# A change to a kernel

A Trainium2 kernel in raw Bass. Each change is traced through the code before it is run; then its result is given, and at the end why.

## The inputs

From the reference program:

~~~python
D_MODEL = 1024
BATCH = 1
SEQ = 512
DEPTH = 2
N_MIXERS = 2
N_RET_LAYERS = (DEPTH + 1) // 2
N_CONV_LAYERS = DEPTH // 2
RET_HEADS = 4
RET_DK = 256
RET_DV = 512
RET_QK = RET_HEADS * RET_DK
RET_V = RET_HEADS * RET_DV
RET_IN = 2 * RET_QK + 2 * RET_V
RET_CHUNK = 128
ROPE_BASE = 10000.0
CONV_WIDTH = 31
MOE_GROUPS = 4
MOE_EXPERTS_PER_GROUP = 8
MOE_EXPERTS = MOE_GROUPS * MOE_EXPERTS_PER_GROUP
MOE_TOPK = 2
MOE_FF = 512
MOE_BLOCK = 128
NORM_EPS = 1e-6
kernel_name = "hybrid_retention_conformer_hmoe"
_drawn_inputs = setup_inputs
def setup_inputs(seed: int = 0) -> dict:
    key = jax.random.key(seed)
    ks = iter(jax.random.split(key, 32))
    D = D_MODEL
    f32 = jnp.float32
    def nrm(shape, scale):
        return jax.random.normal(next(ks), shape, f32) * scale
    x = jax.random.normal(next(ks), (BATCH, SEQ, D), f32)
    offs = jax.random.randint(next(ks), (BATCH, 1), 0, 1024, dtype=jnp.int32)
    positions = (jnp.arange(SEQ, dtype=jnp.int32)[None, :] + offs).astype(jnp.int32)
    return {
        "x": x,
        "positions": positions,
        "norm_mix_g": 1.0 + nrm((DEPTH, D), 0.01),
        "norm_ffn_g": 1.0 + nrm((DEPTH, D), 0.01),
        "ret_w_in": nrm((N_RET_LAYERS, D, RET_IN), D ** -0.5),
        "ret_head_g": 1.0 + nrm((N_RET_LAYERS, RET_V), 0.01),
        "ret_w_out": nrm((N_RET_LAYERS, RET_V, D), RET_V ** -0.5),
        "conv_w_pw1": nrm((N_CONV_LAYERS, D, 2 * D), D ** -0.5),
        "conv_b_pw1": nrm((N_CONV_LAYERS, 2 * D), 0.01),
        "conv_w_dw": nrm((N_CONV_LAYERS, CONV_WIDTH, D), CONV_WIDTH ** -0.5),
        "conv_b_dw": nrm((N_CONV_LAYERS, D), 0.01),
        "conv_ln_g": 1.0 + nrm((N_CONV_LAYERS, D), 0.01),
        "conv_ln_b": nrm((N_CONV_LAYERS, D), 0.01),
        "conv_w_pw2": nrm((N_CONV_LAYERS, D, D), D ** -0.5),
        "conv_b_pw2": nrm((N_CONV_LAYERS, D), 0.01),
        "moe_w_rg": nrm((DEPTH, D, MOE_GROUPS), D ** -0.5),
        "moe_b_rg": nrm((DEPTH, MOE_GROUPS), 0.01),
        "moe_w_re": nrm((DEPTH, D, MOE_EXPERTS), D ** -0.5),
        "moe_b_re": nrm((DEPTH, MOE_EXPERTS), 0.01),
        "moe_w_gate": nrm((DEPTH, MOE_EXPERTS, D, MOE_FF), D ** -0.5),
        "moe_w_up": nrm((DEPTH, MOE_EXPERTS, D, MOE_FF), D ** -0.5),
        "moe_w_down": nrm((DEPTH, MOE_EXPERTS, MOE_FF, D), MOE_FF ** -0.5),
        "final_norm_g": 1.0 + nrm((D,), 0.01),
    }
def setup_inputs(seed=0):
    import zlib
    import numpy as np
    out = dict(_drawn_inputs(seed))
    spreads = {}
    factors = {'ret_head_g': 12.794,
     'conv_b_pw1': 3.908,
     'conv_b_dw': 3.539,
     'conv_ln_g': 33.315,
     'conv_ln_b': 32.31,
     'conv_b_pw2': 21.432,
     'moe_b_rg': 15.118,
     'final_norm_g': 32.057,
     'norm_ffn_g': 5.572,
     'moe_b_re': 4.593}
    for name, (base, spread) in spreads.items():
        noise = np.random.default_rng([zlib.crc32(name.encode()), seed]).standard_normal(out[name].shape)
        drawn = base * np.exp(spread * noise) if base else spread * noise
        out[name] = jnp.asarray(drawn.astype(out[name].dtype))
    for name, factor in factors.items():
        out[name] = (out[name] * factor).astype(out[name].dtype)
    return out
~~~

## The kernel

This version passes the check below. Parts that the changes do not touch are left out, as marked.

~~~python
from contextlib import ExitStack
import numpy as np
import concourse.bass as bass
from concourse import mybir
ALU = mybir.AluOpType
ACT = mybir.ActivationFunctionType
F32 = mybir.dt.float32
F32R = mybir.dt.float32r
I32 = mybir.dt.int32
U32 = mybir.dt.uint32
AX = mybir.AxisListType.X
P = 128
S = 512
D = 1024
NT = S // P
KT = D // P
HEADS, DK, DV = 4, 256, 512
QK, RV = HEADS * DK, HEADS * DV
WIDTH = 31
PAD = WIDTH - 1
NG, NPG = 4, 8
NE = NG * NPG
FF = 512
NL = 2
EPS = 1e-6
BLK = 32
QW = D // 4
GRP = 8
NBLK = 72
BIG = 1.0e6
FAR = 1.0e30
SLOT = 4096
NSLOT = 6
NWT = 4
TILES = 8
C_ID, C_TRI, C_ONE, C_IOTA, C_MOD = 0, 128, 256, 384, 456
C_INV, C_QOFF, C_REV4, C_REV32, C_A = 584, 585, 586, 590, 622
C_EYE, NCONST = 630, 662
G_MIX, G_FFN, G_HEAD, B_PW1, B_DW, LN_G, LN_B, W_DW = 0, 16, 32, 48, 64, 72, 80, 88
NPAR = W_DW + KT * WIDTH
DEPTH = 3
LOOPED = NE // DEPTH * DEPTH
ROUNDS = 2
HELD = (15, 13)
DIAGS = 16
TWO_PI = 6.283185307179586
PI = 3.1415925
ROUND = 12582912.0
TURN = (6.28125, 0.0019350051879882812, 3.0199159819567e-07)
class Link:
    def __init__(self, eng, sem):
        self.eng, self.sem, self.n = eng, sem, 0
    def sent(self, ins):
        ins.then_inc(self.sem, 1)
        self.n = self.n + 1
    def wait(self):
        self.eng.wait_ge(self.sem, self.n)
    def done(self, ins):
        self.sent(ins)
        self.wait()
def program(nc, x_in, pos_in, const_in, decay_in, par_in, w_qk, w_v, w_g, w_out, w_pw1, w_pw2, b_pw2,
            w_router, b_router, w_gu0, w_gu1, w_down, g_final, tok_in, out):
    with ExitStack() as ctx:
        def sb(name, shape, dt=F32):
            return ctx.enter_context(nc.sbuf_tensor(name, shape, dt))
        def sem(name):
            return ctx.enter_context(nc.semaphore(name))
        def sems(name, n):
            return [sem(f"{name}{i}") for i in range(n)]
        def next_tensor():
            return -(-nc.sbuf_base // 32) * 32
        ps = ctx.enter_context(nc.psum_tensor("ps", [P, 8, 512], F32))
# ... lines 73 to 76 left out
        hT = sb("hT", [P, KT, S])
# ... lines 78 to 82 left out
        area_c = sb("area_c", [P, 6144])
        trig_at = next_tensor()
        trig = sb("trig", [P, 2, S])
        const = sb("const", [P, NCONST])
        par = sb("par", [P, NPAR])
        wr = sb("wr", [P, NL, KT, NG + NE])
# ... lines 89 to 95 left out
        coef = sb("coef", [P, 3, 8])
        wts_hi = sb("wts_hi", [P, 8], F32R)
        wts = sb("wts", [P, 8])
        pos = sb("pos", [P, 2 * NT])
# ... lines 100 to 106 left out
        def over(name, shape, under, words):
            return nc.alloc_sbuf_tensor_at(name, shape, F32R, offset=under + 4 * words)
# ... lines 109 to 114 left out
        route_at = 4096
        onehot_r = over("onehot_r", [P, (NT * 2 + 1) * NE], area_c_at, route_at + 1152)
        slot_hot_r = over("slot_hot_r", [P, 8, P], trig_at, 0)
        block_hot_r = over("block_hot_r", [P, 3, 8, NBLK], area_c_at, route_at)
# ... lines 119 to 121 left out
        ident = const[:, C_ID:C_ID + P]
# ... lines 123 to 137 left out
        uT = area_b[:, :].rearrange("p (c s) -> p c s", c=KT)
        qT = area_c[:, 0:1024].rearrange("p (d s) -> p d s", d=2)
        kT = area_c[:, 1024:2048].rearrange("p (d s) -> p d s", d=2)
        tmp = area_c[:, 2048:4096].rearrange("p (d s) -> p d s", d=4)
        ang, turns, low, wrap = (tmp[:, n, :] for n in range(4))
        sin, cos = trig[:, 0, :], trig[:, 1, :]
        decay = area_c[:, 4096:6144].rearrange("p (h s) -> p h s", h=HEADS)
        z = area_c[:, 0:4096].rearrange("p (c s) -> p c s", c=KT)
        sig = area_c[:, 4096:5120].rearrange("p (b s) -> p b s", b=2)
        ln_root, ln_scale = sig[:, 0, :], sig[:, 1, :]
        z_sum = area_c[:, 5120:5632]
        held = [z[:, 4:8, :], ring[:, 2, 0:2048].rearrange("p (c s) -> p c s", c=4)]
        z_squares = area_a[:, :].rearrange("p (c s) -> p c s", c=KT)
        room = area_c[:, route_at:route_at + 2048]
        logitsT = area_c[0:NG + NE, route_at:route_at + S]
        logits = room[:, 512:656].rearrange("p (i e) -> p i e", i=NT)
        le = room[:, 656:784].rearrange("p (i e) -> p i e", i=NT)
        eq = room[:, 784:912].rearrange("p (i e) -> p i e", i=NT)
        block_hot = room[:, 1152:1728].rearrange("p (j b) -> p j b", j=8)
        work = room[:, 0:256].rearrange("p (j e) -> p j e", j=8)
        group_hot = room[:, 1768:1784].rearrange("p (i g) -> p i g", i=NT)
        pick, best, second, gate = (room[:, 1784 + 4 * n:1788 + 4 * n] for n in range(4))
        rank, base = room[:, 1800:1808], room[:, 1808:1816]
        ranki, blki = room[:, 1816:1824].bitcast(I32), room[:, 1824:1832].bitcast(I32)
        count, blocks, upto = room[:, 1832:1864].bitcast(I32), room[:, 1864:1896], room[:, 1896:1928]
        places = [ring[:, n, :] for n in range(NSLOT)] + \
            [area_c[:, 0:SLOT], area_b[:, 0:SLOT], hT[:, :, :].rearrange("p k s -> p (k s)")]
        gfin = bias_2[:, :]
        tok_number = trig[:, 0, :]
        slot_loaded = sems("slot_loaded", 3 * DEPTH)
        x_loaded = sems("x_loaded", NT)
        const_loaded = sem("const_loaded")
        decay_loaded = sem("decay_loaded")
        par_loaded = sem("par_loaded")
# ... lines 172 to 196 left out
        sig_ready, u_ready, z_ready, mean_mm, centred, squared, var_mm, lnroot_ready, zn_ready, \
            zh_ready, pw2_mm, x2_added, pad_zero, dve_conv = (
                sem(n) for n in ("sig_ready", "u_ready", "z_ready", "mean_mm", "centred", "squared", "var_mm",
                                 "lnroot_ready", "zn_ready", "zh_ready", "pw2_mm", "x2_added", "pad_zero",
                                 "dve_conv"))
        def both(name):
            return sems(name, NL)
        wts_ready, rstd_ready, logitT_ready, logitT_mm, logit_mm, exp_arg, exp_ready, onehot_ready, rank_mm, cum_ready, spread_ready, idx_mm, idx_ready = (
            both(n) for n in ("wts_ready", "rstd_ready", "logitT_ready", "logitT_mm", "logit_mm", "exp_arg", "exp_ready", "onehot_ready", "rank_mm", "cum_ready",
                              "spread_ready", "idx_mm", "idx_ready"))
        hot_step, rows_known, pick_mm, staged = (both(n) for n in ("hot_step", "rows_known", "pick_mm", "staged"))
        tok_loaded, slot_known, tok_hot, y_split, y_rounded, first_mm, second_mm, added = (
            both(n) for n in ("tok_loaded", "slot_known", "tok_hot", "y_split", "y_rounded", "first_mm", "second_mm", "added"))
        gu_half = both("gu_half")
        t1_mm, hgT_ready, gu_mm, silu_ready, act_ready, t2_mm, aT_ready, y_mm = (
            both(n) for n in ("t1_mm", "hgT_ready", "gu_mm", "silu_ready", "act_ready", "t2_mm", "aT_ready", "y_mm"))
        after_ret = [64, 64, 64, 64, 0, 0, 0, 0, 0]
        def expert_base(l, s):
            experts = len(range(s // 3, NE, DEPTH))
            return after_ret[s] + l * (16 * experts + in_conv[s])
        slots_of = [(0, 1, 2), (3, 4, 5), (6, 7, 8)]
        in_conv = [32, 32, 16, 16, 0, 0, 0, 0, 0]
        ret_tiles = HEADS * 4 * TILES
        pw1_tiles = 4 * TILES
        def diagonal(c, n):
            return diag[:, c, n, :] if n < DIAGS else diag_more[:, (n - DIAGS) * KT + c, :]
        def tile_column(output, k):
            return (k % 4) * D + (k // 4) * 512 if output else k * 512
# ... lines 225 to 227 left out
        def _(sp):
            def load_slot(s, w):
                sp.dma_start(places[s], w).then_inc(slot_loaded[s], 16)
            qk_all, v_all, g_all, o_all = (w.rearrange("h p c -> (h p) c") for w in (w_qk, w_v, w_g, w_out))
            sp.dma_start(const[:, :], const_in).then_inc(const_loaded, 16)
            for i in range(NT):
                sp.dma_start(x[:, i, :], x_in[i * P:(i + 1) * P, :]).then_inc(x_loaded[i], 16)
            load_slot(0, w_qk[0])
            sp.dma_start(area_b[:, 0:S].bitcast(I32), pos_in.partition_broadcast(P)).then_inc(pos_loaded, 16)
            load_slot(1, w_v[0])
            sp.dma_start(decay[:, :, :], decay_in.rearrange("h p s -> p h s")).then_inc(decay_loaded, 16)
            load_slot(2, w_g[0])
            sp.dma_start(wr[:, :, :, :], w_router).then_inc(router_loaded, 16)
            sp.dma_start(bias_2[:, :], b_pw2.partition_broadcast(P)).then_inc(router_loaded, 16)
            sp.dma_start(bias_r[:, :, :].rearrange("p l e -> p (l e)"), b_router.partition_broadcast(P)) \
# ... lines 243 to 253 left out
            def first_experts(l, tiles):
                sources = [(w_gu0, 0), (w_gu1, 0), (w_down, 0), (w_gu0, 1), (w_gu1, 1), (w_down, 1)]
                for s, (w, e) in enumerate(sources):
                    if s < 4:
                        sp.wait_ge(lo_ready, tiles[s])
                    elif s == 4:
                        sp.wait_ge(tile_used, NWT + tiles[4])
                    load_slot(s, w[l, e])
            first_experts(0, [ret_tiles - n * TILES for n in (3, 2, 1, 0, 0)])
            for l in range(NL):
# ... lines 264 to 272 left out
                sp.wait_ge(idx_mm[l], 1)
                sp.dma_start(tok_number, tok_in.partition_broadcast(P)).then_inc(tok_loaded[l], 16)
                if l == 1:
                    sp.dma_start(gfin, g_final.partition_broadcast(P)).then_inc(gfin_loaded, 16)
# ... lines 277 to 329 left out
        def _(pool):
            def split_lo(n, place, s, at):
                pool.wait_ge(hi_ready, n + 1)
                nc.gpsimd.tensor_tensor(w_lo[:, place, :], ring[:, s, at:at + 512],
                                        w_hi[:, place, :].bitcast(F32), ALU.subtract).then_inc(lo_ready, 1)
# ... lines 335 to 338 left out
            for l in range(NL):
                if l == 1:
                    for n in range(pw1_tiles + 2 * TILES):
                        if n == pw1_tiles + NWT:
                            pool.wait_ge(z_ready, 2)
                            nc.gpsimd.tensor_tensor(z_sum, z[:, 0, :], z[:, 1, :], ALU.add).then_inc(z_summed, 1)
                            for c in (2, 3):
                                pool.wait_ge(z_ready, c + 1)
                                pool.wait_ge(z_summed, c - 1)
                                nc.gpsimd.tensor_tensor(z_sum, z_sum, z[:, c, :], ALU.add).then_inc(z_summed, 1)
                        split_lo(ret_tiles + n, n % NWT, n // TILES % 4, tile_column(False, n % TILES))
                pool.wait_ge(idx_ready[l], 1)
                pool.wait_ge(tok_loaded[l], 16)
                total = pool.value_load(cum[0:1, NE:NE + 1], min_val=NE, max_val=NBLK - 1)
                with pool.Fori(0, total) as t:
                    pool.wait_ge(tok_hot[l], t + 1)
                    pool.nop(nofuse=True)
                    pool.tensor_copy(slot_now[:, :], slots[:, bass.ds(t, 1)]).then_inc(slot_known[l], 1)
                    pool.wait_ge(slot_known[l], t + 1)
                    pool.wait_ge(second_mm[l], t + 1)
                    pool.nop(nofuse=True)
                    nc.gpsimd.tensor_scalar(slot_tok[:, :], tok_number, slot_now[:, 0:1], None,
                                            ALU.is_equal).then_inc(tok_hot[l], 1)
        @block.scalar
        def _(act):
            link = Link(act, act_link)
            def norm_roots(n, x_ready):
                for i in range(NT):
                    x_ready(i)
                    link.done(nc.scalar.activation(xn[:, i, :], x[:, i, :], ACT.Square, accum_out=ss[:, i:i + 1]))
                    nc.scalar.activation(rt[:, i:i + 1], ss[:, i:i + 1], ACT.Sqrt, bias=eps,
                                         scale=1.0 / D).then_inc(root_ready, 1)
            def split_hi(n, place, s, at):
                act.wait_ge(tile_used, n + 1)
                nc.scalar.copy(w_hi[:, place, :], ring[:, s, at:at + 512]).then_inc(hi_ready, 1)
            def norm_hi(n, m, gain, tiles=range(KT)):
                for k in tiles:
                    act.wait_ge(hT_mm, KT * n + k + 1)
                    nc.scalar.activation(hT_hi[:, k, :], ps[:, k, :], ACT.Copy,
                                         scale=par[:, gain + k:gain + k + 1]).then_inc(hThi_ready, 1)
            def turned_x(n):
                for k in range(0, KT, 2):
                    act.wait_ge(hT_mm, KT * n + k + 1)
                    nc.scalar.copy(hT[:, k, :], ps[:, k, :]).then_inc(hT_even, 1)
            def expert_norm(l):
                act.wait_ge(rstd_ready[l], 1)
                for i in range(NT):
                    nc.scalar.activation(xn[:, i, :], x[:, i, :], ACT.Copy, scale=rstd[:, i:i + 1]) \
                        .then_inc(xn_ready, 1)
            def expert_blocks(l):
                act.wait_ge(exp_arg[l], 1)
                nc.scalar.activation(group_exp, group_exp, ACT.Exp).then_inc(exp_ready[l], 1)
                act.wait_ge(exp_arg[l], 2)
                nc.scalar.activation(expert_exp, expert_exp, ACT.Exp).then_inc(exp_ready[l], 1)
                act.wait_ge(cum_ready[l], 1)
                total = act.value_load(cum[0:1, NE:NE + 1], min_val=NE, max_val=NBLK - 1)
                act.wait_ge(idx_ready[l], 1)
                with act.Fori(0, total) as t:
                    act.wait_ge(gu_mm[l], t + 1)
                    nc.scalar.activation(sg_e[:, :], ps[:, 2, 0:P], ACT.Silu).then_inc(silu_ready[l], 1)
                    act.wait_ge(t2_mm[l], t + 1)
                    nc.scalar.copy(aT_e[:, :], ps[:, 3, 0:P]).then_inc(aT_ready[l], 1)
                    act.wait_ge(y_mm[l], t + 1)
                    act.wait_ge(second_mm[l], t + 1)
                    nc.scalar.activation(y_hi[:, :], ps[:, 3, P:P + QW], ACT.Copy,
                                         scale=slots[:, bass.ds(t + NBLK, 1)]).then_inc(y_rounded[l], 1)
            act.dma_start(par[:, :], par_in).then_inc(par_loaded, 16)
            act.wait_ge(par_loaded, 16)
            norm_hi(0, 0, G_MIX, range(0, KT // 2))
            for h in range(HEADS):
                A, B = banks_of[h % 2]
                def split(s, first, last):
                    for k in range(first, last):
                        split_hi(4 * TILES * h + (s * TILES + k), k % NWT, s, tile_column(s == 3, k))
# ... lines 413 to 417 left out
                if h == 0:
# ... lines 419 to 423 left out
                    link.wait()
                    nc.scalar.activation(x_rt, x_ss, ACT.Sqrt, bias=eps, scale=1.0 / D).then_inc(x_root_ready, 1)
                split(0, NWT, TILES)
                if h == 0:
# ... lines 428 to 446 left out
                for i in range(NT):
# ... lines 448 to 451 left out
                    nc.scalar.activation(rt[:, i:i + 1], ss[:, i:i + 1], ACT.Sqrt, bias=x_eps[:, i:i + 1],
                                         scale=1.0 / DV).then_inc(oroot_ready, 1)
                for f in range(NT):
                    act.wait_ge(tr_mm, 4 * h + (f + 1))
                    nc.scalar.activation(oT_hi[:, f, :], ps[:, A + f, :], ACT.Copy,
                                         scale=par[:, 4 * h + G_HEAD + f:4 * h + G_HEAD + f + 1]).then_inc(oT_ready, 1)
                split(3, NWT, TILES)
            turned_x(1)
# ... lines 460 to 462 left out
            def split_conv(first, last):
                for n in range(first, last):
                    if n % TILES == 0:
                        s = n // TILES % 4
                        act.wait_ge(slot_loaded[s], expert_base(1, s) - in_conv[s] + (16 if n < pw1_tiles else 32))
                    split_hi(ret_tiles + n, n % NWT, n // TILES % 4, tile_column(False, n % TILES))
# ... lines 469 to 491 left out
            act.wait_ge(var_mm, 1)
            nc.scalar.activation(ln_root, ps[:, 3, :], ACT.Sqrt, bias=eps, scale=1.0 / D).then_inc(lnroot_ready, 1)
            for k in range(KT):
                act.wait_ge(zn_ready, k + 1)
                nc.scalar.activation(z[:, k, :], z[:, k, :], ACT.Silu, bias=par[:, LN_B + k:LN_B + k + 1],
                                     scale=par[:, LN_G + k:LN_G + k + 1]).then_inc(zh_ready, 1)
                act.wait_ge(zh_ready, k + 1)
                nc.scalar.copy(hT_hi[:, k, :], z[:, k, :]).then_inc(hThi_ready, 1)
# ... lines 500 to 507 left out
        def _(pe):
            def turn_norm(n):
                for i in range(NT):
                    pe.wait_ge(xn_ready, 4 * (n - 1) + i + 1)
                    for k in range(KT):
                        last = nc.tensor.transpose(ps[:, k, i * P:(i + 1) * P], xn[:, i, k * P:(k + 1) * P], ident)
                        if i == NT - 1:
                            last.then_inc(hT_mm, 1)
            def turn_x(added, count):
                for k in range(KT):
                    for i in range(NT):
                        if k == 0:
                            pe.wait_ge(added, count - NT)
                        elif k == KT // 2:
                            pe.wait_ge(added, count - NT + i + 1)
                        last = nc.tensor.transpose(ps[:, k, i * P:(i + 1) * P], x[:, i, k * P:(k + 1) * P], ident)
                    last.then_inc(hT_mm, 1)
            def stay_awake(bank, times):
                for _ in range(times):
                    nc.tensor.matmul(ps[:, bank, :], ident, const[:, 0:512], start=True, stop=True)
            def three(at, lhs, rhs, start, stop):
                nc.tensor.matmul(at, lhs[0], rhs[0], start=start, stop=False)
                nc.tensor.matmul(at, lhs[0], rhs[1], start=False, stop=False)
                return nc.tensor.matmul(at, lhs[1], rhs[0], start=False, stop=stop)
            def product(number, bank, weights_stand, operand=None, begin=True, last=True, tiles=range(TILES),
                        split=None, turned=None, done=None):
                tokens = operand or (hT_hi, hT_lo)
# ... lines 535 to 555 left out
            def pick_rows(l, t):
                pe.wait_ge(rows_known[l], t + 1)
                if not (isinstance(t, int) and t == 0):
                    pe.wait_ge(staged[l], t)
                for i in range(NT):
                    for g in range(4):
                        last = nc.tensor.matmul(ps[32 * g:32 * g + 32, 0, 0:QW], block_rows[:, i, :],
                                                xn[:, i, g * QW:(g + 1) * QW],
                                                start=(i == 0), stop=(i == NT - 1), tile_position=(0, 32 * g))
                last.then_inc(pick_mm[l], 1)
            def turn_block(l, t):
                pe.wait_ge(staged[l], t + 1)
                for c in range(2):
                    last = nc.tensor.transpose(ps[:, 1, c * P:(c + 1) * P], hg[:, c * P:(c + 1) * P], ident)
                last.then_inc(t1_mm[l], 1)
            def route(l):
                for k in range(KT):
                    pe.wait_ge(hT_odd if k % 2 else hT_even, 4 * l + k // 2 + 1)
                    last = nc.tensor.matmul(ps[0:NG + NE, 0, :], wr[:, l, k, :], hT[:, k, :],
                                            start=(k == 0), stop=(k == KT - 1))
                last.then_inc(logitT_mm[l], 1)
                pe.wait_ge(logitT_ready[l], 1)
                for i in range(NT):
                    last = nc.tensor.transpose(ps[:, 1, i * 64:i * 64 + NG + NE], logitsT[:, i * P:(i + 1) * P],
                                               ident[0:NG + NE, 0:NG + NE])
                last.then_inc(logit_mm[l], 1)
                stay_awake(4, 6)
                pe.wait_ge(onehot_ready[l], 1)
                nc.tensor.matmul(ps[:, 5, 0:9 * NE], counting[:, 0, :], onehot_r[:, :], start=True, stop=False)
                for j in range(8):
                    last = nc.tensor.matmul(
                        ps[:, 5, (j + 1) * NE:9 * NE].rearrange("p (r e) -> p r e", e=NE), counting[:, 1, :],
                        onehot_r[:, j * NE:(j + 1) * NE].unsqueeze(1).to_broadcast([P, 8 - j, NE]),
                        start=False, stop=(j == 7))
                last.then_inc(rank_mm[l], 1)
                stay_awake(4, 4)
                for i in range(NT):
                    pe.wait_ge(xn_ready, 4 * (2 * l) + i + 1)
                pick_rows(l, 0)
                turn_block(l, 0)
                pe.wait_ge(spread_ready[l], 1)
                for j in range(8):
                    last = nc.tensor.matmul(ps[:, 7, 0:3 * NBLK].rearrange("p (q b) -> p q b", q=3), slot_hot_r[:, j, :],
                                            block_hot_r[:, :, j, :], start=(j == 0), stop=(j == 7))
                last.then_inc(idx_mm[l], 1)
            def put_rows(half, bank, done):
                for i in range(2):
                    cols = slice((2 * half + i) * P, (2 * half + i + 1) * P)
                    for n, part in enumerate((y_hi, y_lo)):
                        for g in range(4):
                            rows = slice(32 * g, 32 * g + 32)
                            last = nc.tensor.matmul(ps[:, bank + g, i * QW:(i + 1) * QW], slot_tok[rows, cols],
                                                    part[rows, :], start=(i == 0 and n == 0), stop=(i == 1 and n == 1),
                                                    tile_position=(32 * g, 0))
                last.then_inc(done, 1)
            def one_block(l, t, turn, s_gu0, s_gu1, s_down):
# ... lines 612 to 614 left out
                for n, (s, done) in enumerate(((s_gu0, gu_half), (s_gu1, gu_mm))):
# ... lines 616 to 623 left out
                    if n == 0:
                        pe.wait_ge(y_split[l], t + 1)
                        pe.wait_ge(tok_hot[l], t + 1)
                        pe.wait_ge(added[l], 4 * t + 4)
                        put_rows(0, 4, first_mm[l])
                pick_rows(l, t + 1)
                pe.wait_ge(act_ready[l], t + 1)
                nc.tensor.transpose(ps[:, 3, 0:P], a_e[:, :], ident).then_inc(t2_mm[l], 1)
                pe.wait_ge(added[l], 4 * t + 6)
                put_rows(1, 4, second_mm[l])
                turn_block(l, t + 1)
# ... lines 635 to 642 left out
            def experts(l):
# ... lines 644 to 658 left out
                total = pe.value_load(cum[0:1, NE:NE + 1], min_val=NE, max_val=NBLK - 1)
                pe.wait_ge(y_split[l], total + 1)
                pe.wait_ge(tok_hot[l], total + 1)
                pe.wait_ge(added[l], 4 * total + 4)
                put_rows(0, 0, first_mm[l])
                put_rows(1, 4, second_mm[l])
# ... lines 665 to 678 left out
                    def tile(s):
                        return lambda k: 4 * TILES * h + (s * TILES + k)
# ... lines 681 to 727 left out
            def square(r, c):
                return slice(32 * r, 32 * r + 32), slice(32 * c, 32 * c + 32)
# ... lines 730 to 767 left out
        def _(dve):
            link = Link(dve, dve_link)
            V = nc.vector
            def scale_norm(n, tiles=range(NT)):
                for i in tiles:
                    dve.wait_ge(root_ready, 4 * (n - 1) + i + 1)
                    link.done(V.reciprocal(rstd[:, i:i + 1], rt[:, i:i + 1]))
                    if n < 4:
                        V.tensor_scalar(xn[:, i, :], x[:, i, :], rstd[:, i:i + 1], None, ALU.mult) \
                            .then_inc(xn_ready, 1)
                    else:
                        V.scalar_tensor_tensor(out=xn[:, i, :], in0=x[:, i, :], scalar=rstd[:, i:i + 1],
                                               in1=gfin[:, :], op0=ALU.mult, op1=ALU.mult).then_inc(xn_ready, 1)
            def turned_x(n):
                for k in range(1, KT, 2):
                    dve.wait_ge(hT_mm, KT * n + k + 1)
                    V.tensor_copy(hT[:, k, :], ps[:, k, :]).then_inc(hT_odd, 1)
            def expert_norm(l, n):
                dve.wait_ge(root_ready, 4 * (n - 1) + NT)
                V.reciprocal(rstd[:, :], rt[:, :]).then_inc(rstd_ready[l], 1)
            def norm_lo(n, m, gain):
                for k in range(KT):
                    dve.wait_ge(hThi_ready, KT * m + k + 1)
                    V.scalar_tensor_tensor(out=hT_lo[:, k, :], in0=ps[:, k, :], scalar=par[:, gain + k:gain + k + 1],
                                           in1=hT_hi[:, k, :].bitcast(F32), op0=ALU.mult, op1=ALU.subtract) \
                        .then_inc(hTlo_ready, 1)
            def first_max(l, scores, best, rev, n, oh, ready=None):
                shape = [P, NT, n]
                link.done(V.tensor_tensor(eq[:, :, 0:n], scores, best.unsqueeze(2).to_broadcast(shape), ALU.is_equal))
                link.done(V.tensor_tensor(eq[:, :, 0:n], eq[:, :, 0:n], rev.unsqueeze(1).to_broadcast(shape), ALU.mult))
                link.done(V.tensor_reduce(pick[:, :], eq[:, :, 0:n], AX, ALU.max))
                ins = V.tensor_tensor(oh, eq[:, :, 0:n], pick[:, :].unsqueeze(2).to_broadcast(shape), ALU.is_equal)
                if ready is None:
                    link.done(ins)
                else:
                    ins.then_inc(ready, 1)
            def know_rows(l, t):
                first = isinstance(t, int) and t == 0
                if not first:
                    dve.wait_ge(rows_known[l], t)
                    dve.wait_ge(pick_mm[l], t)
                dve.wait_ge(hot_step[l], 2 * t + 1)
                V.tensor_tensor(both_hot[:, :, :], const[:, C_MOD:C_MOD + BLK].unsqueeze(1).to_broadcast([P, 8, BLK]),
                                pos[:, :].unsqueeze(2).to_broadcast([P, 8, BLK]), ALU.is_equal) \
                    .then_inc(hot_step[l], 1)
                dve.wait_ge(hot_step[l], 2 * t + 2)
                V.tensor_tensor(block_rows[:, :, :], both_hot[:, 0:NT, :], both_hot[:, NT:2 * NT, :], ALU.add) \
                    .then_inc(rows_known[l], 1)
                V.tensor_scalar(pos[:, :], pos[:, :], -float(BLK), None, ALU.add).then_inc(hot_step[l], 1)
            def turned_block(l, t, gain):
                dve.wait_ge(t1_mm[l], t + 1)
                for c in range(2):
                    ins = V.tensor_tensor(
                        hgT[:, :, :].rearrange("p (q c) s -> p c q s", c=2)[:, c],
                        ps[:, 1, c * P:(c + 1) * P].rearrange("p (q s) -> p q s", q=4),
                        par[:, gain:gain + KT].rearrange("p (q c) -> p c q", c=2)[:, c].unsqueeze(2)
                        .to_broadcast([P, 4, BLK]), ALU.mult)
                ins.then_inc(hgT_ready[l], 1)
            def stage(l, t):
                if not (isinstance(t, int) and t == 0):
                    dve.wait_ge(t1_mm[l], t)
                dve.wait_ge(pick_mm[l], t + 1)
                V.tensor_copy(hg[:, :], ps[:, 0, 0:QW]).then_inc(staged[l], 1)
            def route(l, gain):
                dve.wait_ge(logitT_mm[l], 1)
                V.tensor_copy(logitsT, ps[0:NG + NE, 0, :]).then_inc(logitT_ready[l], 1)
                dve.wait_ge(logit_mm[l], 1)
                dve.wait_ge(rstd_ready[l], 1)
                for i in range(NT):
                    link.sent(V.scalar_tensor_tensor(out=logits[:, i, :], in0=ps[:, 1, i * 64:i * 64 + NG + NE],
                                                     scalar=rstd[:, i:i + 1], in1=bias_r[:, l, :],
                                                     op0=ALU.mult, op1=ALU.add))
                link.wait()
                lg = logits[:, :, 0:NG]
                link.done(V.tensor_reduce(best[:, :], lg, AX, ALU.max))
                V.tensor_tensor(group_exp.rearrange("p (i g) -> p i g", i=NT), lg,
                                best[:, :].unsqueeze(2).to_broadcast([P, NT, NG]), ALU.subtract) \
                    .then_inc(exp_arg[l], 1)
                first_max(l, lg, best[:, :], const[:, C_REV4:C_REV4 + NG], NG, group_hot[:, :, :])
                link.done(V.tensor_scalar(group_hot[:, :, :], group_hot[:, :, :], -1.0, FAR, ALU.add, ALU.mult))
                for i in range(NT):
# ... lines 849 to 879 left out
                link.done(V.tensor_tensor_scan(upto[:, :], blocks[:, :], blocks[:, :], 0.0, ALU.add, ALU.bypass))
                link.sent(V.tensor_copy(cum[:, 1:NE + 1], upto[:, :]))
                link.done(V.tensor_scalar(count[:, 0:1], upto[:, NE - 1:NE], -1.0, None, ALU.add))
                V.tensor_single_scalar(cum[:, NE + 1:NE + 2], count[:, 0:1], 3, ALU.arith_shift_right) \
                    .then_inc(cum_ready[l], 1)
                link.done(V.tensor_tensor(upto[:, :], upto[:, :], blocks[:, :], ALU.subtract))
                rank3 = ps[:, 5, 0:8 * NE].rearrange("p (j e) -> p j e", j=8)
                link.done(V.tensor_tensor(work[:, :, :], rank3, oh, ALU.mult))
                link.done(V.tensor_reduce(rank[:, :], work[:, :, :], AX, ALU.add))
                link.done(V.tensor_tensor(work[:, :, :], oh, upto[:, :].unsqueeze(1).to_broadcast([P, 8, NE]), ALU.mult))
                link.done(V.tensor_reduce(base[:, :], work[:, :, :], AX, ALU.add))
                V.scalar_tensor_tensor(out=pos[:, :], in0=base[:, :], scalar=float(BLK), in1=rank[:, :],
                                       op0=ALU.mult, op1=ALU.add).then_inc(hot_step[l], 1)
                know_rows(l, 0)
                link.done(V.tensor_copy(ranki[:, :], rank[:, :]))
                link.done(V.tensor_single_scalar(blki[:, :], ranki[:, :], 5, ALU.arith_shift_right))
                link.done(V.tensor_single_scalar(ranki[:, :], ranki[:, :], BLK - 1, ALU.bitwise_and))
                link.done(V.tensor_copy(rank[:, :], ranki[:, :]))
                link.done(V.tensor_tensor(base[:, :], base[:, :], blki[:, :], ALU.add))
                link.done(V.tensor_tensor(block_hot[:, :, :],
                                          const[:, C_IOTA:C_IOTA + NBLK].unsqueeze(1).to_broadcast([P, 8, NBLK]),
                                          base[:, :].unsqueeze(2).to_broadcast([P, 8, NBLK]), ALU.is_equal))
                link.sent(V.tensor_tensor(slot_hot_r[:, :, :],
                                          const[:, C_MOD:C_MOD + P].unsqueeze(1).to_broadcast([P, 8, P]),
                                          rank[:, :].unsqueeze(2).to_broadcast([P, 8, P]), ALU.is_equal))
                stage(l, 0)
                link.sent(V.tensor_tensor(block_hot_r[:, 0], block_hot[:, :, :],
                                          coef[:, 0, :].unsqueeze(2).to_broadcast([P, 8, NBLK]), ALU.mult))
                turned_block(l, 0, gain)
                link.done(V.tensor_tensor(block_hot_r[:, 1], block_hot[:, :, :],
                                          coef[:, 1, :].unsqueeze(2).to_broadcast([P, 8, NBLK]), ALU.mult))
                V.tensor_tensor(block_hot_r[:, 2], block_hot[:, :, :],
                                coef[:, 2, :].unsqueeze(2).to_broadcast([P, 8, NBLK]), ALU.mult) \
                    .then_inc(spread_ready[l], 1)
                know_rows(l, 1)
                dve.wait_ge(idx_mm[l], 1)
                link.done(V.tensor_copy(slots[:, NBLK:2 * NBLK], ps[:, 7, 2 * NBLK:3 * NBLK]))
                link.sent(V.tensor_tensor(slots[:, NBLK:2 * NBLK], slots[:, NBLK:2 * NBLK], ps[:, 7, NBLK:2 * NBLK],
                                          ALU.add))
                link.done(V.tensor_copy(slots[:, 0:NBLK], ps[:, 7, 0:NBLK]))
                V.sem_inc(idx_ready[l], 1)
                link.sent(V.tensor_scalar(y_hi[:, :], const[:, 0:QW], 0.0, None, ALU.mult))
                link.sent(V.tensor_scalar(y_lo[:, :], const[:, 0:QW], 0.0, None, ALU.mult))
                link.done(V.tensor_scalar(slot_tok[:, :], const[:, 0:S], 0.0, None, ALU.mult))
                V.sem_inc(y_split[l], 1)
                V.sem_inc(tok_hot[l], 1)
                V.sem_inc(added[l], 4)
            def add_tile(i, bank):
                return V.tensor_tensor(x[:, i, :].rearrange("p (g c) -> p g c", g=4),
                                       x[:, i, :].rearrange("p (g c) -> p g c", g=4),
                                       ps[:, bank:bank + 4, i % 2 * QW:(i % 2 + 1) * QW], ALU.add)
            def expert_blocks(l, gain, n):
                total = dve.value_load(cum[0:1, NE:NE + 1], min_val=NE, max_val=NBLK - 1)
                with dve.Fori(0, total) as t:
                    dve.wait_ge(first_mm[l], t + 1)
                    add_tile(0, 4).then_inc(added[l], 1)
                    add_tile(1, 4).then_inc(added[l], 1)
                    dve.wait_ge(silu_ready[l], t + 1)
                    V.tensor_tensor(a_e[:, :], sg_e[:, :], ps[:, 2, P:2 * P], ALU.mult).then_inc(act_ready[l], 1)
                    stage(l, t + 1)
                    dve.wait_ge(second_mm[l], t + 1)
                    add_tile(2, 4).then_inc(added[l], 1)
                    turned_block(l, t + 1, gain)
                    add_tile(3, 4).then_inc(added[l], 1)
                    dve.wait_ge(y_rounded[l], t + 1)
                    V.scalar_tensor_tensor(out=y_lo[:, :], in0=ps[:, 3, P:P + QW],
                                           scalar=slots[:, bass.ds(t + NBLK, 1)], in1=y_hi[:, :].bitcast(F32),
                                           op0=ALU.mult, op1=ALU.subtract).then_inc(y_split[l], 1)
                    know_rows(l, t + 2)
                if l == 1:
                    dve.wait_ge(gfin_loaded, 16)
                for i in range(NT):
                    if i % 2 == 0:
                        dve.wait_ge(second_mm[l] if i else first_mm[l], total + 1)
                    dve.wait_ge(added[l], 4 * total + (i + 1))
                    add_tile(i, 4 if i > 1 else 0).then_inc(combined, 1)
                    if i > 1:
# ... lines 957 to 1046 left out
            def glu(j):
                for c in (2 * j, 2 * j + 1):
                    dve.wait_ge(sig_ready, c + 1)
                    V.scalar_tensor_tensor(out=uT[:, c, PAD:PAD + S], in0=ps[:, 4 * (j % 2) + c % 2, :],
                                           scalar=par[:, B_PW1 + c:B_PW1 + c + 1], in1=sig[:, c % 2, :],
                                           op0=ALU.add, op1=ALU.mult).then_inc(u_ready, 1)
# ... lines 1053 to 1093 left out
            def scale_z(k):
                V.tensor_tensor(z[:, k, :], z[:, k, :], ln_scale, ALU.mult).then_inc(zn_ready, 1)
# ... lines 1096 to 1115 left out
_NAMES = ("x_in", "pos_in", "const_in", "decay_in", "par_in", "w_qk", "w_v", "w_g", "w_out", "w_pw1", "w_pw2", "b_pw2",
          "w_router", "b_router", "w_gu0", "w_gu1", "w_down", "g_final", "tok_in")
def shape_constants():
    c = np.zeros((P, NCONST), np.float32)
    p = np.arange(P)
    c[:, C_ID:C_ID + P] = np.eye(P)
    c[:, C_TRI:C_TRI + P] = p[:, None] < p[None, :]
    c[:, C_ONE:C_ONE + P] = 1.0
    c[:, C_IOTA:C_IOTA + NBLK] = np.arange(NBLK)
    c[:, C_MOD:C_MOD + P] = p % BLK
    c[:, C_INV] = np.float32(10000.0) ** (-np.arange(P, dtype=np.float32) / np.float32(P))
    c[:, C_QOFF] = p // BLK - 4
    c[:, C_EYE:C_EYE + BLK] = p[:, None] % BLK == np.arange(BLK)[None, :]
    c[:, C_REV4:C_REV4 + NG] = NG - np.arange(NG)
    c[:, C_REV32:C_REV32 + NE] = NE - np.arange(NE)
    for j in range(8):
        tok = (j % NT) * P + p
        c[:, C_A + j] = tok + 1
    gap = np.arange(S)[None, :] - p[:, None]
    decay = np.zeros((HEADS, P, S), np.float64)
    for h in range(HEADS):
        decay[h] = np.where(gap >= 0, (1.0 - 2.0 ** (-5.0 - h)) ** np.maximum(gap, 0), 0.0) * DK ** -0.5
    return c, decay.astype(np.float32)
def kernel(**inputs):
    import concourse.bacc as bacc
    from concourse.bass_utils import run_bass_kernel_spmd
    a = {k: np.asarray(v) for k, v in inputs.items()}
    const, decay = shape_constants()
    def columns(w):
        return w.reshape(-1, P).T
    def crossed(w):
        return w.reshape(2, 4, 4, BLK, -1).transpose(0, 2, 1, 3, 4).reshape(D, -1)
# ... lines 1148 to 1152 left out
    def slots(w):
        n = w.shape[1]
        return w.reshape(KT, P, n, 512).transpose(2, 1, 0, 3).reshape(n, P, SLOT)
    def tiled(w):
        rows, cols = w.shape[2:]
        return w.reshape(NL, NG, NPG, rows // P, P, cols).transpose(0, 2, 1, 4, 3, 5).reshape(NL, NE, P, SLOT)
# ... lines 1159 to 1175 left out
    aps = [nc.dram_tensor(n, arrays[n].shape, mybir.dt.from_np(arrays[n].dtype), kind="ExternalInput").ap()
           for n in _NAMES]
    out = nc.dram_tensor("out", (S, D), F32, kind="ExternalOutput").ap()
# ... lines 1179 to 1182 left out
~~~

## The check

Each version is built for the chip and then run in the instruction-level simulator with its race detector on. The run must end, and the outputs must be finite and agree with the reference within bounds. A version can fail by a data race, a semaphore race, a deadlock, NaN or inf, wrong values, a read of memory that it has not written, or a refusal by the build. The simulator fills memory that was never written with NaN and refuses most reads of bytes that still belong to an earlier tile.

## Change 1, to the kernel above

~~~diff
--- before.py
+++ after.py
@@ -149,7 +149,7 @@
         held = [z[:, 4:8, :], ring[:, 2, 0:2048].rearrange("p (c s) -> p c s", c=4)]
         z_squares = area_a[:, :].rearrange("p (c s) -> p c s", c=KT)
         room = area_c[:, route_at:route_at + 2048]
-        logitsT = area_c[0:NG + NE, route_at:route_at + S]
+        logitsT = area_c[0:64 + NG + NE, route_at:route_at + S]
         logits = room[:, 512:656].rearrange("p (i e) -> p i e", i=NT)
         le = room[:, 656:784].rearrange("p (i e) -> p i e", i=NT)
         eq = room[:, 784:912].rearrange("p (i e) -> p i e", i=NT)
@@ -159,6 +159,7 @@
         pick, best, second, gate = (room[:, 1784 + 4 * n:1788 + 4 * n] for n in range(4))
         rank, base = room[:, 1800:1808], room[:, 1808:1816]
         ranki, blki = room[:, 1816:1824].bitcast(I32), room[:, 1824:1832].bitcast(I32)
+        slot_of = room[:, 1728:1736].bitcast(I32)
         count, blocks, upto = room[:, 1832:1864].bitcast(I32), room[:, 1864:1896], room[:, 1896:1928]
         places = [ring[:, n, :] for n in range(NSLOT)] + \
             [area_c[:, 0:SLOT], area_b[:, 0:SLOT], hT[:, :, :].rearrange("p k s -> p (k s)")]
@@ -205,8 +206,8 @@
             both(n) for n in ("wts_ready", "rstd_ready", "logitT_ready", "logitT_mm", "logit_mm", "exp_arg", "exp_ready", "onehot_ready", "rank_mm", "cum_ready",
                               "spread_ready", "idx_mm", "idx_ready"))
         hot_step, rows_known, pick_mm, staged = (both(n) for n in ("hot_step", "rows_known", "pick_mm", "staged"))
-        tok_loaded, slot_known, tok_hot, y_split, y_rounded, first_mm, second_mm, added = (
-            both(n) for n in ("tok_loaded", "slot_known", "tok_hot", "y_split", "y_rounded", "first_mm", "second_mm", "added"))
+        blocks_hot, spread_act, rank_ready, slots_hot, tok_loaded, slot_known, tok_hot, y_split, y_rounded, first_mm, second_mm, added = (
+            both(n) for n in ("blocks_hot", "spread_act", "rank_ready", "slots_hot", "tok_loaded", "slot_known", "tok_hot", "y_split", "y_rounded", "first_mm", "second_mm", "added"))
         gu_half = both("gu_half")
         t1_mm, hgT_ready, gu_mm, silu_ready, act_ready, t2_mm, aT_ready, y_mm = (
             both(n) for n in ("t1_mm", "hgT_ready", "gu_mm", "silu_ready", "act_ready", "t2_mm", "aT_ready", "y_mm"))
@@ -348,6 +349,10 @@
                                 nc.gpsimd.tensor_tensor(z_sum, z_sum, z[:, c, :], ALU.add).then_inc(z_summed, 1)
                         split_lo(ret_tiles + n, n % NWT, n // TILES % 4, tile_column(False, n % TILES))
                 pool.wait_ge(idx_ready[l], 1)
+                pool.wait_ge(rank_ready[l], 1)
+                for j in range(8):
+                    nc.gpsimd.tensor_scalar(slot_hot_r[:, j, :], const[:, C_MOD:C_MOD + P], rank[:, j:j + 1], None,
+                                            ALU.is_equal).then_inc(slots_hot[l], 1)
                 pool.wait_ge(tok_loaded[l], 16)
                 total = pool.value_load(cum[0:1, NE:NE + 1], min_val=NE, max_val=NBLK - 1)
                 with pool.Fori(0, total) as t:
@@ -390,6 +395,10 @@
                 nc.scalar.activation(group_exp, group_exp, ACT.Exp).then_inc(exp_ready[l], 1)
                 act.wait_ge(exp_arg[l], 2)
                 nc.scalar.activation(expert_exp, expert_exp, ACT.Exp).then_inc(exp_ready[l], 1)
+                act.wait_ge(blocks_hot[l], 1)
+                for j in range(8):
+                    nc.scalar.activation(block_hot_r[:, 1, j, :], block_hot[:, j, :], ACT.Copy,
+                                         scale=coef[:, 1, j:j + 1]).then_inc(spread_act[l], 1)
                 act.wait_ge(cum_ready[l], 1)
                 total = act.value_load(cum[0:1, NE:NE + 1], min_val=NE, max_val=NBLK - 1)
                 act.wait_ge(idx_ready[l], 1)
@@ -571,13 +580,17 @@
             def route(l):
                 for k in range(KT):
                     pe.wait_ge(hT_odd if k % 2 else hT_even, 4 * l + k // 2 + 1)
-                    last = nc.tensor.matmul(ps[0:NG + NE, 0, :], wr[:, l, k, :], hT[:, k, :],
-                                            start=(k == 0), stop=(k == KT - 1))
+                    at = 64 * (k % 2)
+                    last = nc.tensor.matmul(ps[at:at + NG + NE, 0, :], wr[:, l, k, :], hT[:, k, :],
+                                            start=(k < 2), stop=(k >= KT - 2), tile_position=(0, at))
                 last.then_inc(logitT_mm[l], 1)
                 pe.wait_ge(logitT_ready[l], 1)
                 for i in range(NT):
-                    last = nc.tensor.transpose(ps[:, 1, i * 64:i * 64 + NG + NE], logitsT[:, i * P:(i + 1) * P],
-                                               ident[0:NG + NE, 0:NG + NE])
+                    for at in (0, 64):
+                        rows = slice(at, at + NG + NE)
+                        last = nc.tensor.matmul(ps[:, 1, i * 64:i * 64 + NG + NE], logitsT[rows, i * P:(i + 1) * P],
+                                                ident[rows, rows], start=(at == 0), stop=(at == 64),
+                                                tile_position=(at, 0))
                 last.then_inc(logit_mm[l], 1)
                 stay_awake(4, 6)
                 pe.wait_ge(onehot_ready[l], 1)
@@ -594,6 +607,8 @@
                 pick_rows(l, 0)
                 turn_block(l, 0)
                 pe.wait_ge(spread_ready[l], 1)
+                pe.wait_ge(spread_act[l], 8)
+                pe.wait_ge(slots_hot[l], 8)
                 for j in range(8):
                     last = nc.tensor.matmul(ps[:, 7, 0:3 * NBLK].rearrange("p (q b) -> p q b", q=3), slot_hot_r[:, j, :],
                                             block_hot_r[:, :, j, :], start=(j == 0), stop=(j == 7))
@@ -830,7 +845,7 @@
                 V.tensor_copy(hg[:, :], ps[:, 0, 0:QW]).then_inc(staged[l], 1)
             def route(l, gain):
                 dve.wait_ge(logitT_mm[l], 1)
-                V.tensor_copy(logitsT, ps[0:NG + NE, 0, :]).then_inc(logitT_ready[l], 1)
+                V.tensor_copy(logitsT, ps[0:64 + NG + NE, 0, :]).then_inc(logitT_ready[l], 1)
                 dve.wait_ge(logit_mm[l], 1)
                 dve.wait_ge(rstd_ready[l], 1)
                 for i in range(NT):
@@ -890,27 +905,25 @@
                 link.done(V.tensor_reduce(base[:, :], work[:, :, :], AX, ALU.add))
                 V.scalar_tensor_tensor(out=pos[:, :], in0=base[:, :], scalar=float(BLK), in1=rank[:, :],
                                        op0=ALU.mult, op1=ALU.add).then_inc(hot_step[l], 1)
+                dve.wait_ge(hot_step[l], 1)
+                link.done(V.tensor_copy(ranki[:, :], pos[:, :]))
                 know_rows(l, 0)
-                link.done(V.tensor_copy(ranki[:, :], rank[:, :]))
-                link.done(V.tensor_single_scalar(blki[:, :], ranki[:, :], 5, ALU.arith_shift_right))
-                link.done(V.tensor_single_scalar(ranki[:, :], ranki[:, :], BLK - 1, ALU.bitwise_and))
-                link.done(V.tensor_copy(rank[:, :], ranki[:, :]))
-                link.done(V.tensor_tensor(base[:, :], base[:, :], blki[:, :], ALU.add))
+                link.sent(V.tensor_single_scalar(blki[:, :], ranki[:, :], 5, ALU.arith_shift_right))
+                link.sent(V.tensor_single_scalar(slot_of[:, :], ranki[:, :], BLK - 1, ALU.bitwise_and))
+                link.done(V.tensor_copy(base[:, :], blki[:, :]))
+                V.tensor_copy(rank[:, :], slot_of[:, :]).then_inc(rank_ready[l], 1)
                 link.done(V.tensor_tensor(block_hot[:, :, :],
                                           const[:, C_IOTA:C_IOTA + NBLK].unsqueeze(1).to_broadcast([P, 8, NBLK]),
                                           base[:, :].unsqueeze(2).to_broadcast([P, 8, NBLK]), ALU.is_equal))
-                link.sent(V.tensor_tensor(slot_hot_r[:, :, :],
-                                          const[:, C_MOD:C_MOD + P].unsqueeze(1).to_broadcast([P, 8, P]),
-                                          rank[:, :].unsqueeze(2).to_broadcast([P, 8, P]), ALU.is_equal))
-                stage(l, 0)
+                V.sem_inc(blocks_hot[l], 1)
                 link.sent(V.tensor_tensor(block_hot_r[:, 0], block_hot[:, :, :],
                                           coef[:, 0, :].unsqueeze(2).to_broadcast([P, 8, NBLK]), ALU.mult))
+                stage(l, 0)
                 turned_block(l, 0, gain)
-                link.done(V.tensor_tensor(block_hot_r[:, 1], block_hot[:, :, :],
-                                          coef[:, 1, :].unsqueeze(2).to_broadcast([P, 8, NBLK]), ALU.mult))
                 V.tensor_tensor(block_hot_r[:, 2], block_hot[:, :, :],
                                 coef[:, 2, :].unsqueeze(2).to_broadcast([P, 8, NBLK]), ALU.mult) \
                     .then_inc(spread_ready[l], 1)
+                dve.wait_ge(slots_hot[l], 8)
                 know_rows(l, 1)
                 dve.wait_ge(idx_mm[l], 1)
                 link.done(V.tensor_copy(slots[:, NBLK:2 * NBLK], ps[:, 7, 2 * NBLK:3 * NBLK]))
~~~

### Trace

1. The diff, in order.
 - `logitsT` grows from 36 to 100 partitions, same 512 columns of `area_c`.
 - New view `slot_of`, words 1728 to 1735 of `room`.
 - New semaphores per layer: `blocks_hot`, `spread_act`, `rank_ready`, `slots_hot`.
 - Pool: after the `idx_ready` wait, eight `tensor_scalar` calls write `slot_hot_r` and bump `slots_hot`.
 - ScalarE: after `blocks_hot`, eight activations read `block_hot` and `coef` and write `block_hot_r[:, 1]`.
 - PE: router matmuls alternate between PSUM partitions 0 and 64 of bank 0. The four transposes become pairs of matmuls into bank 1. Two new waits come before the index matmul.
 - VectorE: a taller logits copy, block and slot taken from an integer `pos`, one product and the `slot_hot_r` comparison removed, and a new `slots_hot` wait.

2. Router halves. For k=0, `at` = 0, output partitions 0 to 35; for k=1, `at` = 64, partitions 64 to 99; k=6 and 7 close them. `start=(k < 2)` opens each half once. The Trainium skill's PSUM page puts the zero region at bank times written quadrants, so k=0 clears quadrants 0 and 1 and k=1 clears quadrants 2 and 3. Neither start wipes the other sum.

3. Are partitions 36 to 63 of bank 0 unwritten when `ps[0:64 + NG + NE, 0, :]` is copied? `turn_x` transposes into `ps[:, k, i * P:(i + 1) * P]` for all k, so bank 0 has been written on 128 partitions. The later matmuls take only rows 0 to 35 and 64 to 99 from `logitsT`. The gap rows are finite and unused.

4. Adding the halves. For i=0, matmul `at`=0 starts, `at`=64 stops, into columns 0 to 35 of bank 1; i=3 uses columns 192 to 227. `ident[64:100, 64:100]` is an identity block, so the result is the sum of both halves, transposed. Each new `start` clears bits of groups already finished, and their data stay.
 These are, however, different row tiles (0 and 64) writing one bank back to back. The Trainium skill's PSUM page warns that software must keep different row tiles out of one bank at the same time. No wait separates the pair. This stays a hardware risk; whether the simulator reports it is not shown.

5. Block and slot arithmetic. `pos = base * 32 + rank`. For base 3, rank 40: 136, shift by 5 gives 4, and 136 & 31 gives 8. The old path gave block 3 + 1 = 4 and slot 8. The values agree. `dve.wait_ge(hot_step[l], 1)` precedes the copy to `ranki`, and `link.done` finishes that read before `know_rows(l, 0)` subtracts 32 from `pos`. `link.done` on the copy to `base` counts both earlier `link.sent` increments, so `slot_of` has landed before the copy to `rank`.

6. Space for `slot_of`: `block_hot` ends at 1728 and `group_hot` begins at 1768, so words 1728 to 1735 are free among the printed views. `rank` is written with `rank_ready`, which Pool awaits before reading it. Pool touches only SBUF operands here (`const`, `rank`, `slot_hot_r`), so the engine rule against PSUM is kept.

7. Who orders ScalarE's read of `block_hot` against later writes? `block_hot` occupies `room` words 1152 to 1727. `block_hot_r` is placed at `route_at` with shape 3 x 8 x 72, so its third plane is words 1152 to 1727: the same bytes. The third product on VectorE therefore overwrites `block_hot` in place. Before the change VectorE itself made plane 1 and finished it with `link.done`.
 Now ScalarE reads `block_hot` eight times after `blocks_hot`. VectorE runs plane 0, `stage(l, 0)` and `turned_block(l, 0, gain)`, then plane 2. `stage` waits for `pick_mm` and `turned_block` for `t1_mm`, both from PE before it waits for `spread_act`. VectorE has no `spread_act` wait before plane 2. The overwrite is unordered with the ScalarE reads. In likely timing ScalarE's eight short activations finish while PE still does the pick and turn matmuls, but nothing enforces that.

8. The Pool chain at l=0, followed wait by wait.
 - Pool stops at `pool.wait_ge(idx_ready[l], 1)`, which precedes the new `slot_hot_r` loop. `slots_hot[0]` is 0.
 - VectorE bumps `rank_ready`, `blocks_hot` and `spread_ready`, then stops at `dve.wait_ge(slots_hot[l], 8)`.
 - PE passes `spread_ready`; ScalarE brings `spread_act` to 8; PE stops at `pe.wait_ge(slots_hot[l], 8)`, so no index matmul and no `idx_mm`.
 - The printed increment is `V.sem_inc(idx_ready[l], 1)`, after VectorE's `slots_hot` and `idx_mm` waits.

9. Can anything break that ring? `slots_hot` is raised only in the Pool loop, beyond the `idx_ready` wait. `idx_ready` needs VectorE past `slots_hot` at 8, and also `idx_mm`, which PE gives only after `slots_hot` at 8. Pool waits for VectorE, and VectorE waits for Pool. `rank_ready` cannot help, since Pool awaits it only after `idx_ready`. The unseen parts of `expert_blocks`, `experts`, `kernel`, `one_block` and `product` follow or stand apart from this ring; the unseen part of VectorE's `route` is before it.

10. Remaining places. ScalarE's `blocks_hot` wait sits ahead of `cum_ready`; VectorE raises `cum_ready` earlier in its program, so that order is harmless. ScalarE then stops at `idx_ready` with the others. SP's `tok_number` load waits for `idx_mm`, which never comes, so `trig` is not overwritten early.

11. Weighing. The ring of step 9 holds on every schedule in the first layer: Pool, PE and VectorE stop for good. The overwrite of step 7 is real and its instructions come earlier, but it depends on whether the detector reports an access that timing is likely to separate. The row tiles of step 4 are a lesser risk. The forecast is a hang, with a data race on `block_hot` as the main alternative.

Verdict before the run: it deadlocks (chance of passing: 2 in 100).

### Result

The version failed with a data race.

~~~text
PsumBankConflict: PSUM bank conflict (core 0): PE WRITE(ps) and the earlier PE WRITE(ps) both use PSUM bank 1, partitions 0-31, and nothing orders them: the earlier instruction is PE instruction #1747 and engine PE is only synchronized with PE instructions through #1746. PSUM collision: two Tensor Engine matmuls from different row tiles (stationary operands at SBUF partitions 0 and 64, tiling mode 64x128) write the same PSUM bank quadrant (partitions 0-127 and 0-127) without ordering. The PE array runs different row tiles of one tiling mode concurrently; on trn2 this is NRT error 1004 (PSUM_COLLISION) at 4 or more fp32 columns per matmul and silently wrong sums at 1-2 columns.
Prior Instruction I-2829 :  PE Matmult wait:S[logitT_ready0]>=1 out=[dt.float32@ps_set+512:[[4096, 128], [1, 36]]] in=[dt.float32@const_set:[[662, 36], [1, 36]], dt.float32@area_c_set+4096:[[6144, 36], [1, 128]]] start_tensor_calc=True stop_tensor_calc=False tile_size=(64, 128) tile_position=(0, 0) 
Current Instruction I-2830 :  PE Matmult out=[dt.float32@ps_set+512:[[4096, 128], [1, 36]]] in=[dt.float32@const_set+42432:[[662, 36], [1, 36]], dt.float32@area_c_set+397312:[[6144, 36], [1, 128]]] start_tensor_calc=False stop_tensor_calc=True tile_size=(64, 128) tile_position=(64, 0) 
~~~

## Trying a fix

Step 4 named the pair: PE #1747 (I-2829) and I-2830 write PSUM bank 1 from stationary partitions 0 and 64. Both can contract all 100 rows, with ident columns selecting the half. Steps 7 to 9's race and ring need mending, as does base reading blki without a wait.

~~~diff
--- before.py
+++ after.py
@@ -349,9 +349,9 @@
                                 nc.gpsimd.tensor_tensor(z_sum, z_sum, z[:, c, :], ALU.add).then_inc(z_summed, 1)
                         split_lo(ret_tiles + n, n % NWT, n // TILES % 4, tile_column(False, n % TILES))
-                pool.wait_ge(idx_ready[l], 1)
                 pool.wait_ge(rank_ready[l], 1)
                 for j in range(8):
                     nc.gpsimd.tensor_scalar(slot_hot_r[:, j, :], const[:, C_MOD:C_MOD + P], rank[:, j:j + 1], None,
                                             ALU.is_equal).then_inc(slots_hot[l], 1)
+                pool.wait_ge(idx_ready[l], 1)
                 pool.wait_ge(tok_loaded[l], 16)
                 total = pool.value_load(cum[0:1, NE:NE + 1], min_val=NE, max_val=NBLK - 1)
@@ -588,8 +588,7 @@
                 for i in range(NT):
                     for at in (0, 64):
-                        rows = slice(at, at + NG + NE)
-                        last = nc.tensor.matmul(ps[:, 1, i * 64:i * 64 + NG + NE], logitsT[rows, i * P:(i + 1) * P],
-                                                ident[rows, rows], start=(at == 0), stop=(at == 64),
-                                                tile_position=(at, 0))
+                        last = nc.tensor.matmul(ps[:, 1, i * 64:i * 64 + NG + NE], logitsT[:, i * P:(i + 1) * P],
+                                                ident[0:64 + NG + NE, at:at + NG + NE],
+                                                start=(at == 0), stop=(at == 64))
                 last.then_inc(logit_mm[l], 1)
                 stay_awake(4, 6)
@@ -910,5 +909,5 @@
                 know_rows(l, 0)
                 link.sent(V.tensor_single_scalar(blki[:, :], ranki[:, :], 5, ALU.arith_shift_right))
-                link.sent(V.tensor_single_scalar(slot_of[:, :], ranki[:, :], BLK - 1, ALU.bitwise_and))
+                link.done(V.tensor_single_scalar(slot_of[:, :], ranki[:, :], BLK - 1, ALU.bitwise_and))
                 link.done(V.tensor_copy(base[:, :], blki[:, :]))
                 V.tensor_copy(rank[:, :], slot_of[:, :]).then_inc(rank_ready[l], 1)
@@ -921,4 +920,5 @@
                 stage(l, 0)
                 turned_block(l, 0, gain)
+                dve.wait_ge(spread_act[l], 8)
                 V.tensor_tensor(block_hot_r[:, 2], block_hot[:, :, :],
                                 coef[:, 2, :].unsqueeze(2).to_broadcast([P, 8, NBLK]), ALU.mult) \
~~~

Every bank 1 router matmul now uses the full row tile, so queue order suffices. Gap rows 36 to 63 meet zeros in ident and hold finite transposed x. Pool finishes slots_hot before awaiting idx_ready, and the third product waits for all eight ScalarE reads. The blki wait closes the same-engine read. The remaining risk is a left-out line: how coef is ordered before ScalarE, or who else uses words 1728 to 1735. Chance of passing: 82 in 100.

The patched version passed the check.

The pass confirms the four edits together; no run tested the `idx_ready`, `spread_act` or `blki` edits alone, and a chip was not tried. The conflict is cured: no second row tile is left among the bank 1 router matmuls. What is given up is that tiling of the transposed pair and the overlap of VectorE's third product with ScalarE's reads. PE's own `spread_act` wait is now implied by `spread_ready`.

## Why change 1 failed

The deciding rule is in the Trainium skill's PSUM page: different row tiles may not write one bank at the same time, and software must order them. Queue order does not, because row tiles run concurrently. Before the change one 36-row transpose per `i` left a single row tile.

The fault is not the simulator's alone: the message gives trn2 error 1004 at 4 or more fp32 columns, and each of these matmuls has 36 (this kernel on a chip: not run).

The trace in hindsight. Step 4 found the pair and the rule, but step 11 ranked it "a lesser risk" beneath the hang. `put_rows` shows the rule being respected: its row tiles at `32 * g` each write their own bank, `bank + g`. The conflict is met at `i` = 0, because nothing separates the pair, and PE issues it before it reaches `pe.wait_ge(slots_hot[l], 8)`, so it precedes the ring.

Steps 8 and 9 trace a real cycle by the printed waits, though the failing run stopped before it. The patched version lacks it: Pool writes `slot_hot_r` before its `idx_ready` wait.

The overwrite in step 7 also follows from the words, and the patched version waits for `spread_act` at 8 first. Neither second fault was reported in a run.

Step 5 checked `slot_of` but passed over `blki`, which the copy to `base` read with no wait on its write. The patched version adds that wait; no run shows whether the check would have asked for it.

To carry over. When matmuls use different row tiles of one tiling mode, whether or not they share a contraction, check that they write different PSUM banks or quadrants, or that a wait or an explicit drain orders them. Rank such a pair by where PE meets it, ahead of a hang that lies later in the program.
